# A change to a kernel

A Trainium2 kernel in Tile. Each change is traced through the code before it is run; then its result is given, and at the end why.

## The inputs

From the reference program:

~~~python
D_MODEL = 1024
BATCH = 1
SEQ = 1024
DEPTH = 1
ML_H = 4
ML_HD = D_MODEL // 8
ML_W = ML_H * ML_HD
ML_CONV = 4
ML_CHUNK = 64
ATT_H = 8
ATT_KV = 2
ATT_HD = 64
ATT_W = ATT_H * ATT_HD
WINDOW = 128
ATT_BLOCK = WINDOW
ROPE_THETA = 10000.0
MIX_W = ML_W + ATT_W
IN_COLS = 4 * ML_W + 2 * ML_H + ATT_W + 2 * ATT_KV * ATT_HD
D_FF = 2816
FFN_CONV = 3
N_MOD = 6
RMS_EPS = 1e-6
kernel_name = "hybrid_mlstm_swa_convffn_layer"
_drawn_inputs = setup_inputs
def setup_inputs(seed: int = 0) -> dict:
    key = jax.random.key(seed)
    ks = jax.random.split(key, 24)
    f32 = jnp.float32
    nrm = lambda k, shp, s: jax.random.normal(k, shp, f32) * s
    gain = lambda k, shp: 1.0 + 0.05 * jax.random.normal(k, shp, f32)
    L = DEPTH
    f_bias = jnp.linspace(3.0, 6.0, ML_H, dtype=f32)[None, :] + nrm(ks[7], (L, ML_H), 0.1)
    return {
        "x": nrm(ks[0], (BATCH, SEQ, D_MODEL), 1.0),
        "c": nrm(ks[1], (BATCH, D_MODEL), 1.0),
        "w_ada": nrm(ks[2], (L, D_MODEL, N_MOD * D_MODEL), 0.5 * D_MODEL ** -0.5),
        "b_ada": nrm(ks[3], (L, N_MOD * D_MODEL), 0.02),
        "pre_mix_g": gain(ks[4], (L, D_MODEL)),
        "w_in": nrm(ks[5], (L, D_MODEL, IN_COLS), D_MODEL ** -0.5),
        "ml_conv_w": nrm(ks[6], (L, ML_CONV, 2 * ML_W), ML_CONV ** -0.5),
        "ml_conv_b": nrm(ks[8], (L, 2 * ML_W), 0.02),
        "ml_i_b": nrm(ks[9], (L, ML_H), 0.1),
        "ml_f_b": f_bias,
        "ml_norm_g": gain(ks[10], (L, ML_H, ML_HD)),
        "attn_sinks": nrm(ks[11], (L, ATT_H), 1.0),
        "attn_norm_g": gain(ks[12], (L, ATT_W)),
        "w_out": nrm(ks[13], (L, MIX_W, D_MODEL), MIX_W ** -0.5),
        "post_mix_g": gain(ks[14], (L, D_MODEL)),
        "pre_ffn_g": gain(ks[15], (L, D_MODEL)),
        "w_up": nrm(ks[16], (L, D_MODEL, 2 * D_FF), D_MODEL ** -0.5),
        "ffn_conv_w": nrm(ks[17], (L, FFN_CONV, 2 * D_FF), FFN_CONV ** -0.5),
        "ffn_conv_b": nrm(ks[18], (L, 2 * D_FF), 0.02),
        "w_down": nrm(ks[19], (L, D_FF, D_MODEL), D_FF ** -0.5),
        "post_ffn_g": gain(ks[20], (L, D_MODEL)),
    }
def setup_inputs(seed=0):
    import zlib
    import numpy as np
    out = dict(_drawn_inputs(seed))
    spreads = {}
    factors = {'pre_mix_g': 3.941,
     'ml_conv_b': 64.0,
     'ml_i_b': 200.0,
     'ml_norm_g': 7.908,
     'attn_sinks': 22.9,
     'attn_norm_g': 4.366,
     'post_mix_g': 4.058,
     'pre_ffn_g': 2.942,
     'ffn_conv_b': 7.449,
     'post_ffn_g': 4.208}
    for name, (base, spread) in spreads.items():
        noise = np.random.default_rng([zlib.crc32(name.encode()), seed]).standard_normal(out[name].shape)
        drawn = base * np.exp(spread * noise) if base else spread * noise
        out[name] = __import__('jax').numpy.asarray(drawn.astype(out[name].dtype))
    for name, factor in factors.items():
        out[name] = (out[name] * factor).astype(out[name].dtype)
    return out
~~~

## The kernel

This version passes the check below. Parts that the changes do not touch are left out, as marked.

~~~python
import math
from contextlib import ExitStack
import numpy as np
import concourse.bass as bass
import concourse.tile as tile
from concourse import mybir
from concourse._compat import with_exitstack
F32 = mybir.dt.float32
F32R = mybir.dt.float32r
AF = mybir.ActivationFunctionType
ALU = mybir.AluOpType
AX = mybir.AxisListType
PSUM = bass.MemoryType.PSUM
DRAM = bass.MemoryType.DRAM
P = 128
D = 1024
S = 1024
NB = S // P
KD = D // P
ML_H = 4
HD = 128
# ... lines 22 to 25 left out
NEG = -1e30
C_BADA = 0
C_PREMIX = C_BADA + 48
C_PREFFN = C_PREMIX + 8
# ... lines 30 to 36 left out
NCOL = C_FCB + 2 * NFF
# ... lines 38 to 42 left out
VW = HD + 2
ATT0 = ML_H * VW
MIXC = ATT0 + 512
@with_exitstack
def layer_kernel(
    ctx: ExitStack,
    tc: tile.TileContext,
# ... lines 50 to 55 stand in the diff
    w_up: bass.AP,
    w_down: bass.AP,
    cols: bass.AP,
    rows: bass.AP,
    consts: bass.AP,
    out: bass.AP,
    dbg=None,
):
    nc = tc.nc
    V, A, G, T = nc.vector, nc.scalar, nc.gpsimd, nc.tensor
    def f(ap):
        return ap.bitcast(F32)
    def bc(ap, axis, shape):
        return ap.unsqueeze(axis).to_broadcast(shape)
    def split(hi, lo, src, eng=V):
        return A.copy(hi, src), eng.tensor_tensor(lo, src, f(hi), op=ALU.subtract)
    def mm3(ps, lh, ll, rh, rl, first, last):
        T.matmul(ps, lh, rh, start=first, stop=False)
        T.matmul(ps, lh, rl, start=False, stop=False)
        return T.matmul(ps, ll, rh, start=False, stop=last)
    def rstd_of(dst, ssq, n):
        G.tensor_scalar(dst, ssq, 1.0 / n, EPS, op0=ALU.mult, op1=ALU.add)
        G.tensor_tensor(dst, dst, neghalf[:, : dst.shape[1]], op=ALU.pow)
    cp = ctx.enter_context(tc.tile_pool(name="const", bufs=1))
    drp = ctx.enter_context(tc.tile_pool(name="scratch", bufs=1, space=DRAM))
    ident = cp.tile([P, P], F32, name="ident")
    cv = cp.tile([P, NCOL], F32, name="cv")
    rw = cp.tile([P, 16], F32, name="rw")
    ones = cp.tile([P, P], F32, name="ones")
    neghalf = cp.tile([P, 8], F32, name="neghalf")
    mod = cp.tile([P, 48], F32, name="mod")
    gains = cp.tile([P, 4, 8], F32, name="gains")
# ... lines 88 to 94 stand in the diff
    wp = ctx.enter_context(tc.tile_pool(name="w", bufs=1))
    px = ctx.enter_context(tc.tile_pool(name="psum_x", bufs=1, space=PSUM))
    adap = tc.alloc_tile_pool(name="ada", bufs=1, side="right")
    py = tc.alloc_tile_pool(name="psum_y", bufs=1, space=PSUM)
    mm = lambda name: px.tile([P, 512], F32, tag="mm", bufs=2, name=name)
    pB = lambda name: px.tile([P, 512], F32, tag="B", bufs=2, name=name)
    pA = lambda name: py.tile([P, 512], F32, tag="A", bufs=2, name=name)
# ... lines 102 to 104 left out
    def transposed_pair(i, name):
        return tuple(hp.tile([P, KD, 512], F32R, tag=f"{part}{i}", name=f"{name}{part}{i}") for part in ("hi", "lo"))
# ... lines 107 to 110 left out
    def w_unit(src, w, name, engs=(V,), dst=None):
        raw = w_raw(f"{name}raw")
        nc.sync.dma_start(raw[:, :w], src)
        hi, lo = (dst or w_pair)(name)
        n = w // len(engs)
        for i, eng in enumerate(engs):
            s = slice(i * n, (i + 1) * n)
            split(hi[:, s], lo[:, s], raw[:, s], eng)
        return hi, lo
    cb = adap.tile([P, D], F32, name="cb")
    ubk = adap.tile([P, 4 + S], F32, name="ubk")
    yp = tc.alloc_tile_pool(name="first_qk", bufs=1, side="right")
# ... lines 123 to 128 stand in the diff
        nc.sync.dma_start(w, w_ada[j * P : (j + 1) * P, :])
        return w
    def ada_sum(j, w):
        return V.scalar_tensor_tensor(w, w, 0.5, cb, op0=ALU.mult, op1=ALU.mult, accum_out=mod[:, j : j + 1])
    def behind(dma, mm_):
        tc.add_manual_dep(dma.ins, mm_.ins.name, mybir.DependencyInfo(mybir.DependencyClass.Sync, mybir.DependencyReason.DATA), reason="load in step")
    def order(later, earlier):
        tc.add_manual_dep(later.ins, earlier.ins.name, mybir.DependencyInfo(mybir.DependencyClass.NoSync, mybir.DependencyReason.DATA), reason="order")
    def mod_shift(part, k0, k1):
        s = slice(8 * part + k0, 8 * part + k1)
        V.tensor_tensor(mod[:, s], mod[:, s], cv[:, C_BADA + 8 * part + k0 : C_BADA + 8 * part + k1], op=ALU.add)
    def mod_gain(dst, part, base, k0, k1, plus):
        mod_shift(part, k0, k1)
        V.scalar_tensor_tensor(
            dst[:, k0:k1], mod[:, 8 * part + k0 : 8 * part + k1], plus,
            cv[:, base + k0 : base + k1], op0=ALU.add, op1=ALU.mult,
        )
    units = []
    NU = 22
    def ensure(n):
        while len(units) < min(n, NU):
            u = len(units)
# ... lines 151 to 157 stand in the diff
    ssq = cp.tile([P, NB], F32, name="ssq")
    rst = cp.tile([P, NB], F32, name="rst")
    gb = cp.tile([P, KD], F32, name="gb")
    xs = [block_tile(b, f"x{b}")[:, :D] for b in range(NB)]
    def x_load(b):
        nc.sync.dma_start(xs[b], x[b * P : (b + 1) * P, :])
    def ada_tile(i, j):
        i = i if i < 10 else (i - 10) ^ 1
        if i < 2:
            return ap0.tile([P, D], F32, tag=f"w{i}", name=f"ada{j}")
        return block_tile(i - 2, f"ada{j}")[:, :D]
    adas = {}
    def ada_pair(k, which=(0, 1)):
        for i in which:
            j = (8 + k, k)[i]
            adas[j] = ada_load(j, ada_tile(2 * k + i, j))
    first = []
    def first_load(u, i):
        if len(first) <= u:
            raw = w_raw(f"w{u}raw")
            units.append(w_pair(f"w{u}"))
            first.append((raw, *units[u]))
        c = slice(512 * i, 512 * (i + 1))
        nc.sync.dma_start(first[u][0][:, c], w_in[u][:, c])
    def first_split(u, i):
# ... lines 183 to 188 stand in the diff
        x_load(b)
    nc.sync.dma_start(cv, cols)
    ada_pair(0, (0,))
    x_load(6)
    x_load(7)
    ada_pair(0, (1,))
# ... lines 195 to 200 left out
    nc.sync.dma_start(rw, rows.to_broadcast([P, 16]))
# ... lines 202 to 206 left out
    def x_turn(b):
        V.tensor_scalar(xs[b], xs[b], rst[:, b : b + 1], None, op0=ALU.mult)
        for h in range(2):
            ps = xps[b, h] = (mm, pB)[h](f"xtp{b}")
            for i in range(4):
                T.transpose(ps[:, i * P : (i + 1) * P], xs[b][:, (4 * h + i) * P : (4 * h + i + 1) * P], ident)
    def x_evac(b, h, copy):
        copy(xT[:, 4 * h : 4 * h + 4, b * P : (b + 1) * P], xps[b, h].rearrange("p (a b) -> p a b", a=4))
    def shift_gain(k):
        c = slice(k, k + 1)
        V.tensor_tensor(mod[:, c], mod[:, c], cv[:, C_BADA + k : C_BADA + k + 1], op=ALU.add)
        V.scalar_tensor_tensor(g_mix[:, c], mod[:, 8 + k : 9 + k], cv[:, C_PREMIX + k : C_PREMIX + k + 1], gb[:, c], op0=ALU.mult, op1=ALU.add)
    def h_part(k, t):
        c = slice(k, k + 1)
        hk = xT[:, k, 512 * t : 512 * (t + 1)]
        hi, lo = (part[:, k, :] for part in hT[t])
        return (
            lambda: A.activation(hk, hk, AF.Identity, bias=mod[:, c], scale=g_mix[:, c]),
            lambda: V.tensor_scalar(hk, hk, g_mix[:, c], mod[:, c], op0=ALU.mult, op1=ALU.add),
            lambda: A.copy(hi, hk),
            lambda: V.tensor_tensor(lo, hk, f(hi), op=ALU.subtract),
        )
    C_, D_ = A.copy, V.tensor_copy
# ... lines 230 to 235 stand in the diff
        for i in range(4):
            k = 4 * h + i
            T.matmul(cbs[h][:, i * P : (i + 1) * P], ident[:KD, k : k + 1].to_broadcast([KD, P]), ch8, start=True, stop=True)
    x_turn(0)
    x_square(1)
    x_turn(1)
    x_square(2)
# ... lines 243 to 260 stand in the diff
    w0[0]()
    h0[2]()
    w0[1]()
    h0[3]()
    x_evac(6, 0, C_)
    x_evac(7, 0, D_)
    w1[0]()
# ... lines 268 to 275 stand in the diff
            yield
        shift_gain(k)
    for _ in ada_sums(1):
        pass
    def h_chunk(k):
        if k and k + 3 < KD:
            ada_pair(k + 3)
        sums = ada_sums(k + 2) if k + 2 < KD else iter(())
        if k + 1 < KD:
            for t in range(2):
# ... lines 286 to 288 left out
                next(sums, None)
                rest()
        next(sums, None)
# ... lines 292 to 295 left out
        ensure({1: 3, 3: 4}.get(k, 0))
    ada_left = list(range(16, 48))
    def ada_bg(pool, after=None):
        j = ada_left.pop(0)
        did = ada_sum(j, ada_load(j, pool.tile([P, D], F32, tag="w", bufs=2, name=f"ada{j}")))
        if after is not None:
            order(did, after)
    ends = {}
    def token_group(u, n, evac):
        (h0, l0), (h1, l1) = units[u], units[u + 1]
        uh = [h0[:, : 4 * n].rearrange("p (k n) -> p k n", k=4), h1[:, : 4 * n].rearrange("p (k n) -> p k n", k=4)]
        ul = [l0[:, : 4 * n].rearrange("p (k n) -> p k n", k=4), l1[:, : 4 * n].rearrange("p (k n) -> p k n", k=4)]
        pairs = [(b, h) for p in (0, NB - 2) for h in range(2) for b in (p, p + 1)]
        todo = pairs[:4] + [(b, h) for b in range(2, NB - 2) for h in range(2)] + pairs[4:]
        tiles = {}
        for b, h in todo:
            hi, lo = hT[b // 4]
            ts = slice((b % 4) * P, (b % 4 + 1) * P)
# ... lines 314 to 316 left out
            for k in range(4 * h, 4 * h + 4):
                ends[u, b] = mm3(ps[:, :n], hi[:, k, ts], lo[:, k, ts], uh[h][:, k % 4, :], ul[h][:, k % 4, :], k == 0, k == KD - 1)
            if h:
                evac(b, ps)
    pkv = [p(f"kv{i}") for i in range(2) for p in (pA, pC)]
    pv = [p(f"v{i}") for i in range(2) for p in (mm, pB)]
    def passes(k):
        if k == 0:
            return [(n, b) for t in range(2) for n in range(2) for b in range(4 * t, 4 * t + 4)]
        return [(n, b) for n in ((0, 1) if k < KD - 1 else (1, 0)) for b in range(NB)]
    for k in range(KD):
        h_chunk(k)
        for n, b in passes(k):
                hi, lo = hT[b // 4]
                ts = slice((b % 4) * P, (b % 4 + 1) * P)
                uh, ul = (part[:, (k % 4) * 256 : (k % 4 + 1) * 256] for part in units[2 * (k // 4) + n])
                ps = (pkv, pv)[n][b // 2][:, 256 * (b % 2) : 256 * (b % 2 + 1)]
                mm3(ps, hi[:, k, ts], lo[:, k, ts], uh, ul, k == 0 and b % 2 == 0, k == KD - 1 and b % 2 == 1)
    V.tensor_scalar(nsink, rw[:, 8:16], -1.0, None, op0=ALU.mult)
    front.__exit__(None, None, None)
    ap0.release()
    mix = [block_tile(b, f"mix{b}") for b in range(NB)]
    vscale = 0.25 / math.sqrt(HD)
    def mix_v(b):
        return mix[b][:, :ATT0].rearrange("p (h v) -> p h v", h=ML_H)
    def mix_chunk(b, k):
        return mix_v(b)[:, k, :HD] if k < ML_H else mix[b][:, ATT0 + (k - ML_H) * P : ATT0 + (k - ML_H + 1) * P]
    ap_ = tc.alloc_tile_pool(name="att", bufs=1, side="right")
    khi = ap_.tile([P, S], F32R, name="khi")
    klo = ap_.tile([P, S], F32R, name="klo")
    vat = ap_.tile([P, NB, 2, 65], F32, name="vat")
    G.memset(vat[:, :, :, 64:65], 1.0)
    trig = ap_.tile([P, 2, NB, 32], F32, name="trig")
    nc.scalar.dma_start(trig.rearrange("p t b f -> p (t b f)"), consts[:, K_COS:])
    cos, sin = trig[:, 0], trig[:, 1]
    gates = cp.tile([P, 64], F32, name="gates")
    def rope(dst, src, b, nh):
        cb_ = cos[:, b, :].unsqueeze(1).unsqueeze(1).to_broadcast([P, nh, 2, 32])
        sb_ = sin[:, b, :].unsqueeze(1).to_broadcast([P, nh, 32])
        ta = ap_.tile([P, 256], F32, tag="ra", bufs=2, name=f"ra{b}_{nh}")
        tb = ap_.tile([P, 256], F32, tag="rb", bufs=2, name=f"rb{b}_{nh}")
        ta = ta[:, : nh * 64].rearrange("p (h t f) -> p h t f", h=nh, t=2)
        tb = tb[:, : nh * 64].rearrange("p (h t f) -> p h t f", h=nh, t=2)
        V.tensor_tensor(ta, src, cb_, op=ALU.mult)
        V.tensor_tensor(tb[:, :, 0, :], src[:, :, 1, :], sb_, op=ALU.mult)
# ... lines 362 to 374 stand in the diff
    G.memset(later, 1.0)
    G.affine_select(later, later, pattern=[[1, P]], compare_op=ALU.is_ge, fill=0.0, base=-1, channel_multiplier=-1)
    rsta = cp.tile([P, NB], F32, name="rsta")
    marks = []
    def att_front(gi, b, ps):
        qr = ap_.tile([P, 256], F32, tag="qr", bufs=2, name=f"qr{gi}_{b}")
        rope(qr.rearrange("p (h t f) -> p h t f", h=4, t=2),
             ps[:, :256].rearrange("p (h t f) -> p h t f", h=4, t=2), b, 4)
        pq = pB(f"pq{gi}_{b}")
        for i in range(2):
            T.transpose(pq[:, i * P : (i + 1) * P], qr[:, i * P : (i + 1) * P], ident)
        qhi = ap_.tile([P, 256], F32R, tag="qhi", bufs=2, name=f"qhi{gi}_{b}")
        qlo = ap_.tile([P, 256], F32R, tag="qlo", bufs=2, name=f"qlo{gi}_{b}")
        A.activation(qhi, pq[:, :256], AF.Copy, scale=0.125)
        marks.append(V.scalar_tensor_tensor(qlo, pq[:, :256], 0.125, f(qhi), op0=ALU.mult, op1=ALU.subtract))
        ngm = ap_.tile([P, 4], F32, tag="ngm", bufs=3, name=f"ngm{gi}_{b}")
        mx = ap_.tile([P, 4], F32, tag="mx", bufs=3, name=f"mx{gi}_{b}")
        es = ap_.tile([P, 4], F32, tag="es", bufs=4, name=f"es{gi}_{b}")
        sinks = rw[:, 8:16].rearrange("p (v j) -> p j v", v=2)[:, 2 * gi : 2 * gi + 2, :]
        nsk = nsink.rearrange("p (v j) -> p j v", v=2)[:, 2 * gi : 2 * gi + 2, :]
        sm = ap_.tile([P, 4, P], F32, tag="sm", bufs=4, name=f"sm{gi}_{b}")
        kn = P if b == 0 else 2 * P
        ks = slice((b + 1) * P - kn, (b + 1) * P)
        pss = [pA(f"s{gi}_{b}_{v}")[:, : 2 * kn].rearrange("p (j k) -> p j k", j=2) for v in range(2)]
        for i in range(2):
            for n, (qt, kt) in enumerate(((qhi, khi), (qhi, klo), (qlo, khi))):
                for v in range(2):
                    r = slice(64 * v, 64 * v + 64)
                    T.matmul(pss[v][:, i, :], qt[r, i * P : (i + 1) * P], kt[r, ks], start=n == 0, stop=n == 2)
        smv = sm.rearrange("p (j v) k -> p v j k", v=2)
        for v in range(2):
            si = smv[:, v]
            if b == 0:
                A.copy(si, pss[v])
                G.affine_select(si, si, pattern=[[0, 2], [-1, P]], compare_op=ALU.is_ge, fill=NEG, base=0, channel_multiplier=1)
            else:
                A.copy(si, pss[v][:, :, P:])
                V.copy_predicated(si, bc(later.bitcast(mybir.dt.uint32), 1, [P, 2, P]), pss[v][:, :, :P])
        V.tensor_reduce(mx, sm, axis=AX.X, op=ALU.max)
        V.scalar_tensor_tensor(ngm.rearrange("p (j v) -> p j v", v=2), mx.rearrange("p (j v) -> p j v", v=2), -1.0, nsk, op0=ALU.mult, op1=ALU.min)
        for i in range(4):
            A.activation(sm[:, i, :], sm[:, i, :], AF.Exp, bias=ngm[:, i : i + 1])
        V.tensor_tensor(es.rearrange("p (j v) -> p j v", v=2), ngm.rearrange("p (j v) -> p j v", v=2), sinks, op=ALU.add)
        A.activation(es, es, AF.Exp)
        return sm, es
    def att_back(gi, b, sm, den):
        pt = pB(f"pt{gi}_{b}").rearrange("p (a b) -> p a b", a=4)
        for i in range(4):
            T.transpose(pt[:, i, :], sm[:, i, :], ident)
        pT = ap_.tile([P, 4, P], F32, tag="pT", bufs=4, name=f"pT{gi}_{b}")
        A.copy(pT, pt)
        pTs = [(pT, vat[:, max(b - 1, 0)])]
        if b:
            pN = ap_.tile([P, 4, P], F32, tag="pT", bufs=4, name=f"pN{gi}_{b}")
            G.affine_select(pN, pT, pattern=[[0, 4], [1, P]], compare_op=ALU.is_ge, fill=0.0, base=0, channel_multiplier=-1)
            G.affine_select(pT, pT, pattern=[[0, 4], [-1, P]], compare_op=ALU.is_ge, fill=0.0, base=-1, channel_multiplier=1)
            pTs.insert(0, (pN, vat[:, b]))
        po = pC(f"po{gi}_{b}")[:, :260].rearrange("p (j v d) -> p j v d", j=2, v=2)
        for i in range(4):
            for n, (pt_, va) in enumerate(pTs):
                T.matmul(po[:, i // 2, i % 2, :], pt_[:, i, :], va[:, i % 2, :], start=n == 0, stop=n == len(pTs) - 1)
        V.tensor_tensor(den.rearrange("p (j v) -> p j v", v=2), den.rearrange("p (j v) -> p j v", v=2), po[:, :, :, 64], op=ALU.add)
        V.reciprocal(den, den)
        V.tensor_tensor(
            mix[b][:, ATT0:].rearrange("p (v g j d) -> p g v j d", v=2, g=2, j=2)[:, gi],
            po.rearrange("p j v d -> p v j d")[:, :, :, :64],
            bc(den.rearrange("p (j v) -> p v j", v=2), 3, [P, 2, 2, 64]),
            op=ALU.mult,
        )
        if gi == 1:
            sq = ap_.tile([P, 4, P], F32, tag="sm", bufs=4, name=f"asq{b}")
            A.activation(sq.rearrange("p a b -> p (a b)"), mix[b][:, ATT0:], AF.Square, accum_out=ssq[:, b : b + 1])
            rstd_of(rsta[:, b : b + 1], ssq[:, b : b + 1], 512)
# ... lines 448 to 466 stand in the diff
        def ev(b, ps):
            pending.append((gi, b, *att_front(gi, b, ps)))
            for _ in range(1 + gi):
                ada_bg(ap_, marks[-1])
            if len(pending) > 2:
                att_back(*pending.pop(0))
            if gi == 1 and b == 3:
                rows_.extend(gates_rows())
            if gi == 1 and b == 7:
                gates_columns(*rows_)
# ... lines 477 to 485 stand in the diff
    gi_ = gates[:, 0:32]
    gf_ = gates[:, 32:64]
    tA = cut(0, 32, P)
    tB = cut(32, 32, P)
    tC = cut(64, 32, P)
    V.scalar_tensor_tensor(tA, gf_, -1.0, gf_, op0=ALU.mult, op1=ALU.min)
    A.activation(tA, tA, AF.Exp)
    V.tensor_scalar(tB, tA, 2.0, None, op0=ALU.add)
    V.reciprocal(tB, tB)
    V.tensor_tensor(tA, tA, tB, op=ALU.mult)
    V.tensor_tensor(tB, tA, tA, op=ALU.mult)
# ... lines 497 to 499 left out
    V.scalar_tensor_tensor(tC, tC, 1.0, tA, op0=ALU.add, op1=ALU.mult)
    V.tensor_scalar(tA, gf_, 0.0, None, op0=ALU.min)
    V.scalar_tensor_tensor(tC, tC, -2.0, tA, op0=ALU.mult, op1=ALU.add)
    def gates_rows():
        pg = pC("pg")
        order(T.transpose(pg[:32, 0:P], gi_, ident), ends[8, 3])
        T.transpose(pg[:32, P : 2 * P], tC, ident)
        irow = cut(96, P)
        brow = cut(224, P)
# ... lines 509 to 514 stand in the diff
        V.tensor_tensor(arow, irow, brow, op=ALU.subtract)
        V.tensor_tensor_scan(crow, arow, arow, NEG, op0=ALU.max, op1=ALU.max)
        t1 = cut(736, R)
        t2 = cut(768, R)
        t3 = cut(800, R)
        mrow = cut(832, R)
        mcol = cut(864, R)
# ... lines 522 to 525 left out
        V.tensor_copy(t1[:, 0:1], crow[:, P - 1 : P])
        V.transpose(t3, t1)
        for h in range(ML_H):
            V.tensor_tensor_scan(
                mrow[0:1, 8 * h + 1 : 8 * h + 8], t3[0:1, 8 * h : 8 * h + 7], t2[0:1, 8 * h : 8 * h + 7], 0.0,
                op0=ALU.max, op1=ALU.add,
            )
# ... lines 533 to 539 stand in the diff
        A.activation(frow, brow, AF.Exp)
        A.activation(wrow, arow, AF.Exp, bias=urow[:, P - 1 : P])
        A.activation(t1[:, 0:1], mprev, AF.Exp, bias=urow[:, P - 1 : P])
        return arow, frow, wrow, t1, t2, t3, mprev
    def gates_columns(arow, frow, wrow, t1, t2, t3, mprev):
        pg2 = pC("pg2")
        for i, r in enumerate((arow, frow, wrow)):
            turned = T.transpose(pg2[:, 32 * i : 32 * i + 32], r, ident[:R, :R])
# ... lines 548 to 558 stand in the diff
    lp = tc.alloc_tile_pool(name="ml", bufs=1, side="right")
    def conv_chunk(u, ch, name):
        hi, lo = units[u]
        hi = hi[:, :1024].rearrange("p (k n) -> p k n", k=8)
        lo = lo[:, :1024].rearrange("p (k n) -> p k n", k=8)
        kind, h = name[0], ch % 4
        if kind == "q":
            ub = wp.tile([P, 4 + S], F32, tag="ub", bufs=1, name=f"ub{name}")
        else:
            ub = ubk if h % 2 == 0 else lp.tile([P, 4 + S], F32, tag="ubk", name=f"ub{name}")
        V.memset(ub[:, 0:4], 0.0)
        for t in range(2):
            ps = mm(f"cv{name}_{t}")
            for k in range(KD):
                mm3(ps, hi[:, k, :], lo[:, k, :], hT[t][0][:, k, :], hT[t][1][:, k, :], k == 0, k == KD - 1)
            A.copy(ub[:, 4 + 512 * t : 4 + 512 * (t + 1)], ps)
        y = (yp, lp)[h % 2].tile([P, S], F32, tag=f"y{kind}", name=f"y{name}")
        w = lambda i: cv[:, C_MLCW + 4 * ch + i : C_MLCW + 4 * ch + i + 1]
        A.activation(y, ub[:, 4 : 4 + S], AF.Identity, bias=cv[:, C_MLCB + ch : C_MLCB + ch + 1], scale=w(3))
        for i in range(3):
            V.scalar_tensor_tensor(y, ub[:, 1 + i : 1 + i + S], w(i), y, op0=ALU.mult, op1=ALU.add)
        z = ub[:, 4 : 4 + S]
        A.activation(z, y, AF.Tanh, scale=0.5)
# ... lines 582 to 607 stand in the diff
                bs = slice((4 * g + i) * P, (4 * g + i + 1) * P)
                T.matmul(pS[:, i * P : (i + 1) * P], k[:, bs], q[:, bs], start=True, stop=True)
                T.transpose(pK[:, i * P : (i + 1) * P], k[:, bs], ident)
            sq = lp.tile([P, 4, P], F32, tag="sq", bufs=2, name=f"sq{h}_{g}")
            V.tensor_tensor(sq, pS.rearrange("p (a b) -> p a b", a=4), dm, op=ALU.mult)
            kw = lp.tile([P, 4, P], F32, tag="kw", bufs=2, name=f"kw{h}_{g}")
            V.tensor_tensor(kw, pK.rearrange("p (a b) -> p a b", a=4), bc(ws_c[:, cs], 2, [P, 4, P]), op=ALU.mult)
            for i in range(4):
                b = 4 * g + i
                v = mix_v(b)[:, h, : HD + 1]
                tot = pC(f"tot{h}_{b}")
                T.matmul(tot[:, : HD + 1], sq[:, i, :], v, start=True, stop=b == 0)
                if b > 0:
                    T.matmul(tot[:, : HD + 1], qw[:, i, :], Cst, start=False, stop=True)
                if b < NB - 1:
                    st = pB(f"st{h}_{b}")
                    T.matmul(st[:, : HD + 1], kw[:, i, :], v, start=True, stop=True)
                    Cn = lp.tile([P, 130], F32, tag="C", bufs=3, name=f"C{h}_{b}")
                    if b == 0:
                        V.tensor_copy(Cn[:, : HD + 1], st[:, : HD + 1])
# ... lines 628 to 640 stand in the diff
            V.tensor_tensor(sm, sm, tm, op=ALU.mult)
            rstd_of(sm, sm, HD)
            V.scalar_tensor_tensor(tm, sm, 0.5, tm, op0=ALU.mult, op1=ALU.mult)
            for b in range(4 * g, 4 * g + 4):
                G.tensor_scalar(mix_chunk(b, h), mix_chunk(b, h), tmp[:, b : b + 1], 0.0, op0=ALU.mult, op1=ALU.add)
    def o_group(u, p):
        def ev(b, ps):
            g3 = ps[:, :256].rearrange("p (h v) -> p h v", h=2)
            A.activation(g3, g3, AF.Tanh, scale=0.5)
            ms = mix_v(b)[:, 2 * p : 2 * p + 2, :HD]
            V.scalar_tensor_tensor(ms, g3, 1.0, ms, op0=ALU.add, op1=ALU.mult)
        token_group(u, 256, ev)
    u = 10
# ... lines 654 to 667 stand in the diff
    adap.release()
    py.release()
    op = tc.alloc_tile_pool(name="wout", bufs=1, side="right")
    for k in range(2):
        mod_gain(p_mix, 2, C_POSTMIX, 4 * k, 4 * k + 4, 0.0)
        mod_shift(3, 4 * k, 4 * k + 4)
        mod_gain(g_ffn, 4, C_PREFFN, 4 * k, 4 * k + 4, 1.0)
# ... lines 675 to 677 left out
    for i, col in enumerate((p_mix, p_ffn)):
        T.transpose(pr[:8, i * P : (i + 1) * P], col, ident)
    V.tensor_copy(prow, pr[:8, : 2 * P].rearrange("p (a b) -> p a b", a=2))
    for i in range(2):
        nc.sync.dma_start(g_dram[i : i + 1, :].rearrange("o (k c) -> (o k) c", k=KD), prow[:, i, :])
    def row_broadcast(i, name, after=None):
        t = wp.tile([P, 4 + S], F32, tag="ub", name=name)[:, :D]
        dma = nc.sync.dma_start(t, g_dram[i : i + 1, :].to_broadcast([P, D]))
# ... lines 686 to 689 left out
    ensure(u + 3)
    o_group(u, 0)
    ensure(u + 4)
    wo = []
    for k in range(KD):
        raw = w_raw(f"woraw{k}")
        nc.sync.dma_start(raw[:, :D], w_out[k * P : (k + 1) * P, :])
        wo.append([op.tile([P, D], F32R, name=f"wo{part}{k}") for part in ("hi", "lo")])
        split(*wo[k], raw[:, :D], G if k % 2 == 0 else V)
    o_group(u + 2, 1)
    py = tc.alloc_tile_pool(name="psum_z", bufs=1, space=PSUM)
    pU = lambda name: py.tile([P, D], F32, tag="u", bufs=2, name=name)
    halves = [slice(512 * h, 512 * (h + 1)) for h in range(2)]
    ssb = cp.tile([P, 2, NB], F32, name="ssb")
    rsb = cp.tile([P, 2, NB], F32, name="rsb")
# ... lines 705 to 707 left out
    F = [hp.tile([P, KD, 512], F32, tag=tag, name=f"F{i}") for i, tag in enumerate(("hi1", "lo1"))]
    def mix_t(b):
        mhi, mlo = (t[:, :D].rearrange("p (a b) -> p a b", a=KD) for t in w_pair(f"mt{b}"))
        for h in range(2):
            ps = pB(f"mtp{b}_{h}")
            for i in range(4):
                k = 4 * h + i
                T.transpose(ps[:, i * P : (i + 1) * P], mix_chunk(b, k), ident)
            for i in range(4):
                k = 4 * h + i
                gc = cv[:, C_MIXG + k : C_MIXG + k + 1]
                A.activation(mhi[:, k, :], ps[:, i * P : (i + 1) * P], AF.Copy, scale=gc)
# ... lines 720 to 745 left out
    def up_tees(j):
        if j not in tees:
            g, v = up_raw(j, 0), up_raw(j, 1)
            t12, t34 = (mixp.tile([P, MIXC], F32, tag=f"mix{3 + i}", name=f"T{j}_{i}") for i in range(2))
# ... lines 750 to 757 left out
    def fensure(n):
        for at in range(len(wq), min(n, len(flat))):
# ... lines 760 to 770 left out
            splits.append(split(w[:, 0], w[:, 1], src))
# ... lines 772 to 776 left out
    def pair_sums(b):
        ts = slice(b * P, (b + 1) * P)
        f11, f12, f21, f22 = F[0][:, :4, ts], F[0][:, 4:, ts], F[1][:, :4, ts], F[1][:, 4:, ts]
        s1, s2, s3, s4 = (t.rearrange("p (a b) -> p a b", a=4) for i in PAIR[b] for t in half_tiles(i, f"s{i}_{b}"))
        V.tensor_tensor(s1, f21, f22, op=ALU.add)
        V.tensor_tensor(s2, s1, f11, op=ALU.subtract)
        V.tensor_tensor(s3, f11, f21, op=ALU.subtract)
        V.tensor_tensor(s4, f12, s2, op=ALU.subtract)
        return s1, s2, s3, s4
    def rstd(dst, ssq):
        V.tensor_scalar(dst, ssq, 1.0 / D, EPS, op0=ALU.mult, op1=ALU.add)
        G.tensor_tensor(dst, dst, neghalf[:, :1], op=ALU.pow)
    sums = []
    mts = [mix_t(0)]
    for b in range(NB):
        if b + 1 < NB:
            mts.append(mix_t(b + 1))
        mhi, mlo = mts[b]
        if b >= NB - 3:
            fensure(2 * (b - NB + 4))
# ... lines 797 to 799 left out
        for cs in halves:
            for k in range(KD):
                mm3(y[:, cs], mhi[:, k, :], mlo[:, k, :], wo[k][0][:, cs], wo[k][1][:, cs], k == 0, k == KD - 1)
        m = 0 if b == 6 else b
        t = block_tile(m, f"t{b}")[:, :D]
        A.activation(t, y, AF.Square, accum_out=ssb[:, 0, b : b + 1])
# ... lines 806 to 808 left out
        V.tensor_tensor(xb, xb, t, op=ALU.add)
        nc.scalar.dma_start(x1_dram[b * P : (b + 1) * P, :], xb)
        t = block_tile(m, f"tq{b}")[:, :D]
        A.activation(t, xb, AF.Square, accum_out=ssb[:, 1, b : b + 1])
# ... lines 813 to 815 left out
        ts = slice((b % 4) * P, (b % 4 + 1) * P)
        for h in range(2):
            ps = mm(f"ht{b}_{h}")
            th = t[:, 512 * h : 512 * (h + 1)]
            for i in range(4):
                T.transpose(ps[:, i * P : (i + 1) * P], th[:, i * P : (i + 1) * P], ident)
            for i in range(4):
                k = 4 * h + i
                e, src = F[b // 4][:, k, ts], ps[:, i * P : (i + 1) * P]
                if h == 0:
                    V.tensor_scalar(e, src, g_ffn[:, k : k + 1], mod[:, 24 + k : 25 + k], op0=ALU.mult, op1=ALU.add)
                else:
                    A.activation(e, src, AF.Identity, bias=mod[:, 24 + k : 25 + k], scale=g_ffn[:, k : k + 1])
# ... lines 829 to 831 left out
        if 4 <= b < 7:
            sums.append(pair_sums(b - 4))
    op.release()
    sp = tc.alloc_tile_pool(name="sums", bufs=1, side="right")
    S1, S2, S3, S4 = (pair_tile(sp, f"S{i}", f"S{i}") for i in (1, 2, 3, 4))
    def pair_split(b):
        ts = slice(b * P, (b + 1) * P)
        for s, dst in zip(sums[b], (S1, S2, S3, S4)):
# ... lines 840 to 845 left out
    def up_product(ps, j, i, first, last):
        fensure(flat.index((j, i)) + 6)
        w, a = wq[j, i], left[i]
        for k in range(4):
            ks = slice(k * P, (k + 1) * P)
            st, en = first and k == 0, last and k == 3
            T.matmul(ps, w[:, 0, ks], a[:, 0, k, :], start=st, stop=False, skip_group_check=True)
            T.matmul(ps, w[:, 0, ks], a[:, 1, k, :], start=False, stop=False, skip_group_check=True)
            ends = T.matmul(ps, w[:, 1, ks], a[:, 0, k, :], start=False, stop=en, skip_group_check=True)
        hist.append(ends)
    def conv3(src, ch, t):
        w = lambda i: cv[:, C_FCW + 3 * ch + i : C_FCW + 3 * ch + i + 1]
        A.activation(t, src, AF.Identity, bias=cv[:, C_FCB + ch : C_FCB + ch + 1], scale=w(2))
        for tap in (1, 0):
            sh = 2 - tap
            V.scalar_tensor_tensor(t[:, sh:], src[:, : S - sh], w(tap), t[:, sh:], op0=ALU.mult, op1=ALU.add)
    NP = 11
    a_dram = drp.tile([7, NP, P, 512], F32, name="a_dram")
    PLANE = {1: 0, 7: 1, 2: 2, 4: 3, 5: 4, 6: 5, 3: 6}
    aT = {}
    def ff_tile(tag, name):
        pool, kw = (wp, dict(bufs=1)) if tag == "ub" else (wp, dict(bufs=3)) if tag == "lo" else (mixp, {})
        n = {"ub": 4 + S, "lo": 4 * VG}.get(tag, MIXC)
        return pool.tile([P, n], F32, tag=tag, name=name, **kw)[:, :D]
    gate_c = {}
    def up_early(j):
        ps = pB(f"e{j}")
        ug = ff_tile(("mix0", "ub", "lo", "lo")[j], f"ug{j}")
        up_product(ps, j, 1, True, True)
        A.copy(ug[:, 512:], ps)
# ... lines 876 to 878 left out
    def up(j):
# ... lines 880 to 908 left out
        V.tensor_tensor(yg, yg, yv, op=ALU.mult)
        aT[j] = yg
        if j % 2:
# ... lines 912 to 914 left out
            tags = ("lo", "ub") if j == 1 else ("lo", "lo") if j < NFF - 1 else ("mix3", "mix4")
# ... lines 916 to 927 left out
    sums.append(pair_sums(3))
# ... lines 929 to 939 left out
    def resident(r):
        if r not in rb:
            if r in HOME:
                mates = [q for q in HOME if HOME[q] == HOME[r]]
                t = hp.tile([P, 2, 4, 512], F32, tag=HOME[r], name=f"rb{r}")
                rb.update({q: t[:, n] for n, q in enumerate(mates)})
# ... lines 946 to 951 left out
    units = [(i, r) for i in (1, 2, 5, 6, 7, 3, 4) for r in range(NP)]
# ... lines 953 to 990 left out
    def densure(n):
        for at in range(len(uq), min(n, len(units))):
            i, r = units[at]
            a, w = d_source(i, r)
            pair = []
            for part, src in (("A", a), ("B", w)):
                t = d_slot(f"{part}{i}_{r}")
                split(t[:, 0], t[:, 1], src)
                pair.append(t)
            uq[i, r] = pair
    def d_unit(ps, i, r, first, last, tbs):
        a, w = uq[i, r]
        for tb in tbs:
            ts = slice(tb * P, (tb + 1) * P)
            T.matmul(ps[tb], a[:, 0, ts], w[:, 0], start=first and r == 0, stop=False, skip_group_check=True)
            T.matmul(ps[tb], a[:, 0, ts], w[:, 1], start=False, stop=False, skip_group_check=True)
            ends = T.matmul(ps[tb], a[:, 1, ts], w[:, 0], start=False, stop=last and r == NP - 1, skip_group_check=True)
        hist.append(ends)
    def d_product(ps, i, first, n=NP):
        for r in range(n):
            densure(units.index((i, r)) + AHEAD)
# ... lines 1012 to 1018 left out
    for tb in range(4):
        A.copy(sn[tb], X[tb])
# ... lines 1021 to 1029 left out
    for tb in range(4):
        A.copy(s5[tb], Y[tb])
    d_product(X, 6, False)
    for tb in range(4):
        A.copy(sn[tb], X[tb])
# ... lines 1035 to 1037 left out
    for tb in range(4):
        V.tensor_tensor(c22[tb], s5[tb], X[tb], op=ALU.add)
        A.activation(s5[tb], c22[tb], AF.Square, accum_out=ssb[:, 1, 4 + tb : 5 + tb])
        V.tensor_scalar(ssb[:, 1, 4 + tb : 5 + tb], ssb[:, 1, 4 + tb : 5 + tb], D * EPS, None, op0=ALU.add)
        V.tensor_tensor(c22[tb], c22[tb], g2b[:, 512:], op=ALU.mult)
        x1s.append(ff_tile(f"mix{4 + tb}", f"x1_{tb}"))
# ... lines 1044 to 1049 left out
    for r in range(NP - TAIL, NP):
        densure(units.index((4, r)) + 1)
# ... lines 1052 to 1054 left out
        A.activation(junk, y0[tb], AF.Square, accum_out=ssb[:, 0, tb : tb + 1])
        rstd_of(rs, ssb[:, 0, tb : tb + 1], D)
        V.tensor_tensor(y0[tb], y0[tb], g2b, op=ALU.mult)
        V.scalar_tensor_tensor(y0[tb], y0[tb], rs, x1s[tb], op0=ALU.mult, op1=ALU.add)
        nc.sync.dma_start(out[tb * P : (tb + 1) * P, :], y0[tb])
    x1s = []
    for tb in range(4):
        x1s.append(ff_tile(f"mix{4 + tb}", f"x1_{4 + tb}"))
        nc.sync.dma_start(x1s[tb], x1_dram[(4 + tb) * P : (5 + tb) * P, :])
    for n, tb in enumerate((2, 0, 1, 3)):
# ... lines 1065 to 1069 left out
        A.activation(junk, X[tb], AF.Square, accum_out=ssb[:, 0, b : b + 1])
        V.tensor_tensor(yg, X[tb], g2b[:, :512], op=ALU.mult)
        V.tensor_scalar(rs, s2[:, 0:1], s2[:, 1:2], 1.0 / D, op0=ALU.add, op1=ALU.mult)
        G.tensor_tensor(rs, rs, neghalf[:, :1], op=ALU.pow)
        for h, src in enumerate((yg, c22[tb])):
# ... lines 1075 to 1078 left out
def _constants():
    k = np.zeros((P, NCONST), np.float32)
    k[:, K_ID : K_ID + P] = np.eye(P, dtype=np.float32)
    half = 32
    inv = (10000.0 ** (-np.arange(half) / half)).astype(np.float32)
    ang = np.arange(S, dtype=np.float32)[:, None] * inv[None, :]
    for base, fn in ((K_COS, np.cos), (K_SIN, np.sin)):
        t = fn(ang.astype(np.float64)).astype(np.float32).reshape(NB, P, half)
        k[:, base : base + NB * half] = t.transpose(1, 0, 2).reshape(P, NB * half)
    return k
def _columns(v):
    return v.reshape(-1, P).T
def _layout(inputs):
    g = {n: np.asarray(a) for n, a in inputs.items()}
    w_in = g["w_in"][0]
    qk, vm, om, gt, qa, ka, va = np.split(w_in, [1024, 1536, 2048, 2056, 2568, 2696], axis=1)
    heads = [0, 4, 1, 5, 2, 6, 3, 7]
    qa = np.concatenate([qa[:, 64 * h : 64 * h + 64] for h in heads], axis=1)
    half_units = lambda w: w.reshape(2, 4, P, w.shape[1]).transpose(0, 2, 1, 3).reshape(2, P, -1)
    chunk_unit = lambda w: w.reshape(1, KD, P, w.shape[1]).transpose(0, 2, 1, 3).reshape(1, P, -1)
    w_vg = half_units(np.concatenate([vm[:, :256], gt], axis=1))
    pair = [half_units(np.concatenate([ka, va], axis=1)), half_units(vm[:, 256:])]
    parts = [w[i : i + 1] for i in range(2) for w in pair]
    parts += [half_units(qa[:, :256]), half_units(qa[:, 256:])]
    for h in range(ML_H):
        parts.append(chunk_unit(qk[:, 128 * h : 128 * h + 128]))
        parts.append(chunk_unit(qk[:, 512 + 128 * h : 512 + 128 * h + 128]))
    for p in range(2):
        parts.append(half_units(om[:, 256 * p : 256 * p + 256]))
    w_up = g["w_up"][0].reshape(KD, P, 2, NFF, P).transpose(3, 2, 1, 0, 4).reshape(2 * NFF, P, D)
    cv = np.concatenate(
        [
            _columns(g["b_ada"][0]),
            _columns(g["pre_mix_g"][0]),
            _columns(g["pre_ffn_g"][0]),
            _columns(g["post_mix_g"][0]),
            _columns(g["post_ffn_g"][0]),
            _columns(g["ml_norm_g"][0].reshape(-1)),
            _columns(g["attn_norm_g"][0]),
            g["ml_conv_w"][0].reshape(4, 8, P).transpose(2, 1, 0).reshape(P, 32),
            _columns(g["ml_conv_b"][0]),
            g["ffn_conv_w"][0].reshape(3, 2 * NFF, P).transpose(2, 1, 0).reshape(P, 6 * NFF),
            _columns(g["ffn_conv_b"][0]),
# ... lines 1122 to 1132 stand in the diff
        "w_up": w_up,
        "w_down": g["w_down"][0],
        "cols": cv,
        "rows": rows,
        "consts": _constants(),
    }
def kernel(**inputs):
# ... lines 1140 to 1143 left out
    for name, a in _layout(inputs).items():
        a = np.ascontiguousarray(a)
        arrays[f"in_{name}_dram"] = a
        args.append(nc.dram_tensor(f"in_{name}_dram", a.shape, mybir.dt.from_np(a.dtype), kind="ExternalInput").ap())
    args.append(nc.dram_tensor("out_dram", (S, D), F32, kind="ExternalOutput").ap())
# ... lines 1149 to 1151 left out
    return r.results[0]["out_dram"].reshape(1, S, D)
~~~

## The check

Each version is built for the chip and then run in the instruction-level simulator with its race detector on. The run must end, and the outputs must be finite and agree with the reference within bounds. A version can fail by a data race, a semaphore race, a deadlock, NaN or inf, wrong values, a read of memory that it has not written, or a refusal by the build. The simulator fills memory that was never written with NaN and refuses most reads of bytes that still belong to an earlier tile. Tile gives a tile its slot at its first write; tiles of one tag take their slots in the order in which the code first writes them, while other ready work may be reordered; a deadlock over slots is found when the kernel is built.

## Change 1, to the kernel above

~~~diff
--- before.py
+++ after.py
@@ -50,6 +50,7 @@
     x: bass.AP,
     w_ada: bass.AP,
     c: bass.AP,
+    ccol: bass.AP,
     w_vg: bass.AP,
     w_in: bass.AP,
     w_out: bass.AP,
@@ -88,7 +89,7 @@
     nsink = cp.tile([P, 8], F32, name="nsink")
     g_mix, g_ffn, p_mix, p_ffn = (gains[:, i, :] for i in range(4))
     g_dram = drp.tile([2, D], F32, name="g_dram")
-    u_dram = drp.tile([32, P], F32, name="u_dram")
+    u_dram = drp.tile([2, 32, P], F32, name="u_dram")
     x1_dram = drp.tile([S, D], F32, name="x1_dram")
     hp = ctx.enter_context(tc.tile_pool(name="hT", bufs=1))
     mixp = ctx.enter_context(tc.tile_pool(name="mix", bufs=1))
@@ -123,6 +124,7 @@
     ap0 = tc.alloc_tile_pool(name="start", bufs=1, side="right")
     xT = ap0.tile([P, KD, S], F32, name="xT")
     ch8, th8 = (ap0.tile([KD, P], F32, name=n) for n in ("ch8", "th8"))
+    cc8, tc8 = (ap0.tile([P, KD], F32, name=n) for n in ("cc8", "tc8"))
     V.memset(ones, 1.0)
     V.memset(neghalf, -0.5)
     def ada_load(j, w):
@@ -151,7 +153,7 @@
             if u in (4, 5):
                 units.append(w_unit(w_vg[u - 4], 4 * VG, f"w{u}"))
             else:
-                units.append(w_unit(w_in[u if u < 4 else u - 2], 1024, f"w{u}", (G if u >= 10 else V,)))
+                units.append(w_unit(w_in[u if u < 4 else u - 2], 1024, f"w{u}"))
     front = tc.manual_schedule()
     front.__enter__()
     hT = [transposed_pair(i, "hT") for i in range(2)]
@@ -183,6 +185,7 @@
         raw, hi, lo = (t[:, 512 * i : 512 * (i + 1)] for t in first[u])
         return lambda: A.copy(hi, raw), lambda: V.tensor_tensor(lo, raw, f(hi), op=ALU.subtract)
     nc.scalar.dma_start(ch8, c.rearrange("o (k m) -> (o k) m", k=KD))
+    nc.scalar.dma_start(cc8, ccol)
     x_load(0)
     nc.sync.dma_start(ident, consts[:, K_ID : K_ID + P])
     for b in range(1, 6):
@@ -230,6 +233,9 @@
     x_square(0)
     A.activation(th8, ch8, AF.Tanh, scale=0.5)
     V.scalar_tensor_tensor(ch8, th8, 1.0, ch8, op0=ALU.add, op1=ALU.mult)
+    A.activation(tc8, cc8, AF.Tanh, scale=0.5)
+    V.scalar_tensor_tensor(cc8, tc8, 1.0, cc8, op0=ALU.add, op1=ALU.mult)
+    V.tensor_scalar(cc8, cc8, 0.5, None, op0=ALU.mult)
     cbs = []
     for h in range(2):
         cbs.append((mm, pB)[h](f"cb{h}"))
@@ -243,18 +249,25 @@
     for h in range(2):
         A.copy(cb[:, 512 * h : 512 * (h + 1)], cbs[h])
     x_evac(0, 1, D_)
+    mps = []
+    def ada_product(j):
+        if not mps:
+            mps.append(pA("mod0"))
+        for k in range(KD):
+            T.matmul(mps[0][:, j : j + 1], adas[j][:, k * P : (k + 1) * P], cc8[:, k : k + 1], start=k == 0, stop=k == KD - 1)
     for b in range(2, NB):
         x_turn(b)
         if b + 1 < NB:
             x_square(b + 1)
         x_evac(b - 2, 0, C_)
-        x_evac(b - 1, 1, D_)
+        x_evac(b - 1, 1, D_ if b < 6 else C_)
         if b == 5:
             V.scalar_tensor_tensor(gb, cv[:, C_BADA + 8 : C_BADA + 16], 1.0, cv[:, C_PREMIX : C_PREMIX + 8], op0=ALU.add, op1=ALU.mult)
-            ada_sum(8, adas[8])
+            ada_product(8)
         if b == 6:
-            ada_sum(0, adas[0])
-            shift_gain(0)
+            ada_product(0)
+    V.tensor_tensor(mod[:, 0:1], mps[0][:, 0:1], cv[:, C_BADA : C_BADA + 1], op=ALU.add)
+    V.scalar_tensor_tensor(g_mix[:, 0:1], mps[0][:, 8:9], cv[:, C_PREMIX : C_PREMIX + 1], gb[:, 0:1], op0=ALU.mult, op1=ALU.add)
     h0, h1 = h_part(0, 0), h_part(0, 1)
     w0, w1 = first_split(0, 0), first_split(1, 0)
     h0[1]()
@@ -268,8 +281,8 @@
     w1[1]()
     h1[1]()
     h1[2]()
-    x_evac(7, 1, D_)
     h1[3]()
+    x_evac(7, 1, C_)
     def ada_sums(k):
         for j in (8 + k, k):
             ada_sum(j, adas[j])
@@ -362,13 +375,16 @@
         V.tensor_tensor(tb[:, :, 1, :], src[:, :, 0, :], sb_, op=ALU.mult)
         G.tensor_tensor(dst[:, :, 0, :], ta[:, :, 0, :], tb[:, :, 0, :], op=ALU.subtract)
         G.tensor_tensor(dst[:, :, 1, :], ta[:, :, 1, :], tb[:, :, 1, :], op=ALU.add)
-    def kv_evac(b, ps):
-        kr = ap_.tile([P, 256], F32, tag="qr", bufs=2, name=f"kr{b}")
+    krs = {}
+    def k_turn(b):
+        ps = pkv[b // 2][:, 256 * (b % 2) : 256 * (b % 2 + 1)]
+        kr = krs[b] = ap_.tile([P, 256], F32, tag="qr", bufs=2, name=f"kr{b}")
         rope(kr[:, :P].rearrange("p (h t f) -> p h t f", h=2, t=2),
              ps[:, :P].rearrange("p (h t f) -> p h t f", h=2, t=2), b, 2)
         A.copy(vat[:, b, :, :64], ps[:, P : 2 * P].rearrange("p (v d) -> p v d", v=2))
+    def k_split(b):
         pk = pB(f"pk{b}")
-        T.transpose(pk[:, :P], kr[:, :P], ident)
+        T.transpose(pk[:, :P], krs[b][:, :P], ident)
         ts = slice(b * P, (b + 1) * P)
         split(khi[:, ts], klo[:, ts], pk[:, :P])
     later = ap_.tile([P, P], F32, name="later")
@@ -448,19 +464,28 @@
             G.tensor_scalar(mix[b][:, ATT0:], mix[b][:, ATT0:], rsta[:, b : b + 1], 0.0, op0=ALU.mult, op1=ALU.add)
     def v_evac(b, p, ps):
         A.activation(mix_v(b)[:, 2 * p : 2 * p + 2, :HD], ps.rearrange("p (h v) -> p h v", h=2), AF.Copy, scale=vscale)
+    second = tc.manual_schedule(engines={mybir.EngineType.DVE})
+    second.__enter__()
     ensure(6)
     for b in range(NB):
         v_evac(b, 1, pv[b // 2][:, 256 * (b % 2) : 256 * (b % 2 + 1)])
-    for b in range(NB):
-        kv_evac(b, pkv[b // 2][:, 256 * (b % 2) : 256 * (b % 2 + 1)])
     def v_gates(b, ps):
         v_evac(b, 0, ps[:, :256])
         A.copy(gates.rearrange("p (g b) -> p g b", g=8)[:, :, b], ps[:, 256:264])
+        if b + 2 < NB:
+            k_turn(b + 2)
+        k_split(b)
+        ada_bg(ap_)
+        if b == 3:
+            ensure(7)
     for b in range(NB):
         G.memset(mix_v(b)[:, :, HD : HD + 1], vscale)
+    k_turn(0)
+    k_turn(1)
     token_group(4, VG, v_gates)
     V.tensor_tensor(gates.rearrange("p (g b) -> p g b", g=8), gates.rearrange("p (g b) -> p g b", g=8), bc(rw[:, 0:8], 2, [P, 8, NB]), op=ALU.add)
-    ensure(7)
+    ensure(8)
+    second.__exit__(None, None, None)
     rows_ = []
     def att_group(u, gi):
         pending = []
@@ -477,9 +502,8 @@
         token_group(u, 256, ev)
         while pending:
             att_back(*pending.pop(0))
-    ensure(8)
     att_group(6, 0)
-    gcol = cp.tile([P, 5, 32], F32, name="gcol")
+    gcol = cp.tile([P, 4, 32], F32, name="gcol")
     gt_ = yp.tile([P, D], F32, tag="yk", name="gate_rows")
     R = 32
     cut = lambda i, n, r=R: gt_[:r, i : i + n]
@@ -509,6 +533,7 @@
         arow = cut(352, P)
         crow = cut(480, P)
         urow = cut(608, P)
+        erow = cut(896, P)
         V.tensor_copy(irow, pg[:R, 0:P])
         V.tensor_copy(arow, pg[:R, P : 2 * P])
         V.tensor_tensor_scan(brow, ones[:R, :], arow, 0.0, op0=ALU.mult, op1=ALU.add)
@@ -533,7 +558,9 @@
         V.transpose(mcol, mrow)
         mprev = mcol[:, 0:1]
         V.tensor_scalar(urow, crow, mprev, -1.0, op0=ALU.max, op1=ALU.mult)
-        nc.sync.dma_start(u_dram, urow)
+        A.activation(erow, urow, AF.Exp, bias=mprev)
+        for i, r in enumerate((urow, erow)):
+            nc.sync.dma_start(u_dram[i], r)
         V.tensor_tensor(brow, urow, brow, op=ALU.subtract)
         frow = irow
         wrow = crow
@@ -548,11 +575,9 @@
             if i == 0:
                 order(turned, ends[8, 7])
         V.tensor_scalar(t2, ident[:R, :R], t1[:, 0:1], None, op0=ALU.mult)
-        V.tensor_scalar(t3, ident[:R, :R], mprev, None, op0=ALU.mult)
         T.matmul(pg2[:, 96:128], ones[:R, :], t2, start=True, stop=True)
-        T.matmul(pg2[:, 128:160], ones[:R, :], t3, start=True, stop=True)
-        V.tensor_copy(gcol, pg2[:, 0:160].rearrange("p (a b) -> p a b", a=5))
-    a_c, fl_c, ws_c, dec_c, mp_c = (gcol[:, i, :] for i in range(5))
+        V.tensor_copy(gcol, pg2[:, 0:128].rearrange("p (a b) -> p a b", a=4))
+    a_c, fl_c, ws_c, dec_c = (gcol[:, i, :] for i in range(4))
     ensure(10)
     att_group(8, 1)
     ap_.release()
@@ -582,26 +607,24 @@
         V.scalar_tensor_tensor(y, z, 1.0, y, op0=ALU.add, op1=ALU.mult)
         return y
     def ml_head(h, q, k):
-        ub = lp.tile([P, NB, P], F32, tag="U", bufs=1, name=f"U{h}")
+        ub = lp.tile([P, 2, NB, P], F32, tag="U", bufs=2, name=f"U{h}")
         nc.sync.dma_start(
-            ub.rearrange("p a b -> p (a b)"),
-            u_dram[8 * h : 8 * h + 8, :].rearrange("(o a) b -> o (a b)", o=1).to_broadcast([P, S]),
+            ub.rearrange("p i a b -> p i (a b)"),
+            u_dram[:, 8 * h : 8 * h + 8, :].rearrange("i a b -> i (a b)").unsqueeze(0).to_broadcast([P, 2, S]),
         )
         sums = lp.tile([P, 8], F32, tag="sums", bufs=2, name=f"sums{h}")
-        den = lp.tile([P, 8], F32, tag="mden", bufs=2, name=f"mden{h}")
         tmp = lp.tile([P, 8], F32, tag="mtmp", bufs=2, name=f"mtmp{h}")
         Cst = None
         for g in range(2):
             cs = slice(8 * h + 4 * g, 8 * h + 4 * g + 4)
-            us = ub[:, 4 * g : 4 * g + 4, :]
+            us, es = (ub[:, i, 4 * g : 4 * g + 4, :] for i in range(2))
             dm = lp.tile([P, 4, P], F32, tag="dm", bufs=2, name=f"dm{h}_{g}")
-            G.tensor_tensor(dm, us, bc(a_c[:, cs], 2, [P, 4, P]), op=ALU.add)
-            G.affine_select(dm, dm, pattern=[[0, 4], [1, P]], compare_op=ALU.is_ge, fill=NEG, base=0, channel_multiplier=-1)
-            A.activation(dm, dm, AF.Exp)
+            for i in range(4):
+                c = 8 * h + 4 * g + i
+                A.activation(dm[:, i, :], us[:, i, :], AF.Exp, bias=a_c[:, c : c + 1])
+            G.affine_select(dm, dm, pattern=[[0, 4], [1, P]], compare_op=ALU.is_ge, fill=0.0, base=0, channel_multiplier=-1)
             qw = lp.tile([P, 4, P], F32, tag="qw", bufs=2, name=f"qw{h}_{g}")
-            G.tensor_tensor(qw, us, bc(mp_c[:, cs], 2, [P, 4, P]), op=ALU.add)
-            A.activation(qw, qw, AF.Exp)
-            G.tensor_tensor(qw, qw, q[:, 512 * g : 512 * (g + 1)].rearrange("p (a b) -> p a b", a=4), op=ALU.mult)
+            G.tensor_tensor(qw, es, q[:, 512 * g : 512 * (g + 1)].rearrange("p (a b) -> p a b", a=4), op=ALU.mult)
             pS = pA(f"mS{h}_{g}")
             pK = pB(f"mK{h}_{g}")
             for i in range(4):
@@ -628,13 +651,13 @@
                     else:
                         V.scalar_tensor_tensor(Cn[:, : HD + 1], Cst, dec_c[:, 8 * h + b : 8 * h + b + 1], st[:, : HD + 1], op0=ALU.mult, op1=ALU.add)
                     Cst = Cn[:, : HD + 1]
-                A.copy(mix_chunk(b, h), tot[:, :HD])
-                V.tensor_copy(den[:, b : b + 1], tot[:, HD : HD + 1])
+                A.copy(mix_v(b)[:, h, : HD + 1], tot[:, : HD + 1])
+                de = mix_v(b)[:, h, HD : HD + 1]
+                V.scalar_tensor_tensor(tmp[:, b : b + 1], de, -1.0, de, op0=ALU.mult, op1=ALU.max)
                 jk = lp.tile([P, P], F32, tag="jk", bufs=1, name=f"jk{h}_{b}")
                 A.activation(jk, tot[:, :HD], AF.Square, accum_out=sums[:, b : b + 1])
             gs = slice(4 * g, 4 * g + 4)
-            tm, de, sm = tmp[:, gs], den[:, gs], sums[:, gs]
-            V.scalar_tensor_tensor(tm, de, -1.0, de, op0=ALU.mult, op1=ALU.max)
+            tm, sm = tmp[:, gs], sums[:, gs]
             V.tensor_tensor(tm, tm, fl_c[:, cs], op=ALU.max)
             V.reciprocal(tm, tm)
             V.tensor_tensor(sm, sm, tm, op=ALU.mult)
@@ -654,14 +677,10 @@
     for h in range(ML_H):
         ensure(u + 2)
         q = conv_chunk(u, h, f"q{h}")
-        for _ in range((2, 1, 1, 1)[h]):
-            ada_bg(lp)
         u += 1
         ensure(u + 2)
         k = conv_chunk(u, 4 + h, f"k{h}")
         u += 1
-        for _ in range((0, 1, 1, 1)[h]):
-            ada_bg(lp)
         ml_head(h, q, k)
     lp.release()
     yp.release()
@@ -1122,11 +1141,16 @@
         ],
         axis=1,
     )
+    w_ada = np.ascontiguousarray(g["w_ada"][0].T)
+    for j in (0, 8):
+        b = slice(j * P, (j + 1) * P)
+        w_ada[b] = g["w_ada"][0][:, b].reshape(KD, P, P).transpose(1, 0, 2).reshape(P, D)
     rows = np.concatenate([g["ml_i_b"][0], g["ml_f_b"][0], g["attn_sinks"][0]])[None, :]
     return {
         "x": g["x"].reshape(S, D),
-        "w_ada": g["w_ada"][0].T,
+        "w_ada": w_ada,
         "c": g["c"].reshape(1, D),
+        "ccol": _columns(g["c"]),
         "w_vg": w_vg,
         "w_in": np.concatenate(parts, axis=0),
         "w_out": g["w_out"][0],
~~~

### Trace

1. Hunks in order.
 - Signature: adds `ccol`. `u_dram` becomes `[2, 32, P]`. `cc8`, `tc8` are added in `ap0`.
 - `ensure`: the split of units from 10 on moves from G to V.
 - Start: `cc8` is loaded and put through silu. `ada_product` writes columns 8 and 0 of a `pA` tile. Some evacuations move from V to A.
 - K path: `kv_evac` becomes `k_turn` and `k_split` (tag `qr`), called from `v_gates` under a DVE manual schedule, with `ada_bg` added.
 - Gates: `erow` at 896, `gcol` loses a plane, `mp_c` goes.
 - `ml_head`: `U` is doubled with `bufs=2`, `dm` is exponentiated before masking, and `qw` comes from `es`. The denominator goes into the mix tile.
 - The `ada_bg` calls in the head loop go.
 - Host: blocks 0 and 8 of `w_ada` are relaid, and `ccol` is added.

2. Arguments. The signature reads x, w_ada, c, ccol, w_vg, and the dict of `_layout` has the same order. `_columns(g["c"])` gives [128, 8] with entry [p, k] = c[128k+p]. The relaid block gives w[p, k·128+m] = W[128k+p, 128j+m]. `T.matmul(mps[0][:, j : j + 1], adas[j][:, k * P : (k + 1) * P], cc8[:, k : k + 1], ...)` therefore sums over p and k to output m. The factor 0.5 that `ada_sum` applied is now `V.tensor_scalar(cc8, cc8, 0.5, ...)`. The `.T` of a C-ordered array makes `ascontiguousarray` copy, so the host assignment is legal. The values match.

3. Does the second `start=True` in the `mod0` bank damage column 8? By the Trainium skill's PSUM page, `first_mm` clears bits and not data, and column 8 is complete after its k = 7. Column 0 starts only at b = 6, and TensorE matmuls run in order. Both V reads take one PSUM tensor each. `kv0` and `kv1` in tag A need both slots, and `mod0` has its last reads before those matmuls. This closes.

4. Does any later line need mod column 8 in SBUF? `shift_gain(0)` is gone. `g_mix[:, 0:1]` reads `mps[0][:, 8:9]` and `gb`, the same formula, and `mod[:, 0:1]` is written before `h0[1]()`. `x_evac(6, 1)` runs at b = 7 and `x_evac(7, 1)` after `h1[3]()`. It fills chunks 4 to 7 only, while h1 reads chunk 0. This closes.

5. Slot order of `qr`, 2 slots. `k_turn(0)` and `k_turn(1)` take both. At b = 0, `k_turn(2)` is written before `k_split(0)`, whose transpose frees kr0. Is that a cycle? The first write of kr2 is G's subtract. V only makes `ta` and `tb`, whose slots were last read by earlier G ops, and then goes on. T transposes kr0 with no need of kr2. G then gets the slot. A middle trip, b = 3, has kr5 waiting for kr3 in the same way. At b = 6 and 7 no new kr is made. `todo` evacuates b = 0 to 7 in order. No cycle follows from the printed lines; the PSUM choice of `token_group` is left out.

6. DVE order. `ensure(7)` at b = 3 splits unit 6 on V. The printed `lo` tag has `bufs=3`, and unit 6 gets the slot of unit 2, last read by the passes at k = 7. Unit 7 follows unit 4 and is written after `token_group(4, ...)`. The ada sums use two `w` slots, and V reaches each sum in turn. Nothing here waits on a later V instruction.

7. Ada count. `ada_left` holds 32. The old calls were 8 + 16 + 5 + 3 = 32, and the new ones are 8 + 8 + 16 = 32. Every column 16 to 47 is still made.

8. Gate rows. `mcol` ends at 896 and `erow` ends at 1024, the width of `gt_`. The bias `mprev` is written before. `erow` = exp(mprev − max(crow, mprev)), at most 1, which equals the old `qw` factor. `gcol` with 4 planes matches `pg2[:, 0:128]`. The DRAM source [2, 1024], broadcast to [128, 2, 1024], matches `ub`. Both row stores are tracked through the tile `u_dram`.

9. Space. `U` grows from 4096 to 16384 bytes, while `w` in `lp` (8192) and `mden` go. Pool `lp`: 4112 + 8192 (two y) + 16384 (`U`) + 16384 (`dm`, `qw`, `sq`, `kw`) + 1560 + 512 = 47144 bytes plus small tiles. Pool `ap_`, at the same base, has `khi` and `klo` 8192, `vat` 4160, `trig` 2048, `ra`/`rb` 4096, `later` 512, `qr`/`qhi`/`qlo` 6144, and `sm`, `pT`, `w` 24576: 49728 bytes plus small tiles. `lp` fits under what `ap_` needed.

10. Denominator. `A.copy(mix_v(b)[:, h, : HD + 1], tot[:, : HD + 1])` overwrites v's constant column, but both matmuls reading v are written earlier. Head h alone uses that column. `tmp[:, b]` is |de| before the `max` with `fl_c`. This closes.

11. `dm`. The old order was add, `affine_select` with `fill=NEG`, then Exp, so masked entries gave 0. The new order is `A.activation(dm[:, i, :], us[:, i, :], AF.Exp, bias=a_c[:, c : c + 1])` and then the select. How large is the argument where source s > target t? It is a_s − max(crow_t, mprev). `arow` is i − brow, with brow the running sum of log-sigmoid f, so a_s grows with s while crow_t covers only sources up to t. The i bias cancels in the difference.

12. Size of that growth. `pre_mix_g` is about 3.94 and `w_in` has deviation 1/sqrt(1024), so the f preactivation has deviation about 4.1, around a bias near 3 for head 0. The mean of −log sigmoid is then about 0.56 + 0.12 = 0.68 a token. Over 127 tokens that is about 86, with a spread near 16. The i gate, also of deviation about 4, adds a few units at the late maximum. Float32 exp overflows above about 88.7. For t near 0 and s near 127, the argument is around 89 ± 16, in eight blocks of head 0. Some block almost surely exceeds the limit, and ScalarE writes +inf into `dm`. Heads 1 to 3, with biases 4 to 6, mostly stay below.

13. Does the inf reach the result? The select keeps only t ≥ s and replaces the rest by 0.0. It is a replacement and not a product, so `sq` is finite. At kept positions the argument is at most 0. The final values would agree with the reference; the inf exists only on the way, in the output of the activation.

14. Weighing. Layout, slots, space and counts close. The one certain departure is the unmasked Exp: with these scaled gains it yields inf in `dm` before `G.affine_select(..., fill=0.0, ...)` clears it. A check that looks at instruction results meets it as an inf on the way. If only final outputs are judged, the select removes it and the version passes. The forecast is a non-finite value first met in head 0's `dm` activation.

Verdict before the run: it produces NaN or inf (chance of passing: 34 in 100).

### Result

The version produced NaN or inf.

~~~text
NonfiniteError: dt.float32@U0_3028_set+128:[[2048, 128], [1, 128]]_acted has 14 nonfinite elements, 0.08544921875%
~~~

## Trying a fix

Steps 11 to 13 found it. `U0` is head 0's U tile; offset 128 is block 1 of its first plane, and 14 of 16384 elements are 0.0854%. The repair must mask `us` before the exponential, while keeping the per-block `bias=a_c` activations.

~~~diff
--- before.py
+++ after.py
@@ -620,8 +620,8 @@
             us, es = (ub[:, i, 4 * g : 4 * g + 4, :] for i in range(2))
             dm = lp.tile([P, 4, P], F32, tag="dm", bufs=2, name=f"dm{h}_{g}")
+            G.affine_select(dm, us, pattern=[[0, 4], [1, P]], compare_op=ALU.is_ge, fill=NEG, base=0, channel_multiplier=-1)
             for i in range(4):
                 c = 8 * h + 4 * g + i
-                A.activation(dm[:, i, :], us[:, i, :], AF.Exp, bias=a_c[:, c : c + 1])
-            G.affine_select(dm, dm, pattern=[[0, 4], [1, P]], compare_op=ALU.is_ge, fill=0.0, base=0, channel_multiplier=-1)
+                A.activation(dm[:, i, :], dm[:, i, :], AF.Exp, bias=a_c[:, c : c + 1])
             qw = lp.tile([P, 4, P], F32, tag="qw", bufs=2, name=f"qw{h}_{g}")
             G.tensor_tensor(qw, es, q[:, 512 * g : 512 * (g + 1)].rearrange("p (a b) -> p a b", a=4), op=ALU.mult)
~~~

Masked places hold `NEG`, which a bias of moderate size leaves near -1e30, so Exp gives 0. At kept places the argument is a_s minus a running maximum that includes a_s, so the result is at most about 1. The select already works out of place for `pN`, and the tile sizes stay the same. The remaining risk is a second fault in the new gate, K or denominator code that the early stop hid; it weighs little. Chance of passing: 88 in 100.

The patched version passed the check.

The run confirms that masking `us` with `NEG` before the exponential removes the overflow, and that no second fault stopped the check; the patched version was not run on a chip. The patch cures the fault and keeps the per-block `bias=a_c` activations. It gives up only the new order of Exp before select: each Exp on `dm` now waits for the select on G.

## Why change 1 failed

The deciding rule comes from the message: this check fails a version on a non-finite result of an activation, even where a later select would overwrite it. Before the change, `fill=NEG` went in ahead of `A.activation(dm, dm, AF.Exp)`, so masked entries became 0 and the arguments at kept positions were at most 0.

A chip would likely give the right result (not run): by the code, `fill=0.0` overwrites every entry with t < s, the only ones that can overflow, before `sq` reads `dm`.

The trace in hindsight. The forecast was right. Steps 11 and 12 decided it: Exp before the mask, and an estimated decay near 86 over 127 tokens in head 0, against a limit near 88.7. Block 0's Exp is written earlier on the same engine, so block 0 likely stayed finite, as "Some block almost surely exceeds the limit" allows. The pass of the patched version bears out the other closings, among them the slots, DVE order, space and `erow`, because it keeps all those lines. Step 11's "The i bias cancels in the difference" is too broad: it holds where crow_t is the maximum, and not in general where mprev is, as mprev need not carry the same bias. The inputs scale `ml_i_b` by 200, so this can shift the argument by tens in a block where mprev wins. Step 5 rested in part on left-out lines of `token_group`, and step 6 on the unprinted `w_pair`. Step 13's claim that final values would agree was not run.

To carry over. When a causal mask moves from before an Exp to after it, bound the argument at the masked positions with the test's input scales, since this check rejects an inf that a later select would overwrite.
